# A change to a kernel

A Trainium2 kernel in raw Bass. Each change is traced through the code before it is run; then its result is given, and at the end why.

## The inputs

From the reference program:

~~~python
D_MODEL = 1024
BATCH = 1
SEQ = 256
DEPTH = 1
CTX_LEN = 256
GRID_W = 64
D_MIX = D_MODEL
RW_WIDTH = D_MIX // 2
RW_HEAD = 64
RW_HEADS = RW_WIDTH // RW_HEAD
DECAY_LORA = 64
AAA_LORA = 64
MLA_WIDTH = D_MIX - RW_WIDTH
MLA_HEADS = 8
QK_NOPE = 64
QK_ROPE = 32
QK_DIM = QK_NOPE + QK_ROPE
V_HEAD = MLA_WIDTH // MLA_HEADS
Q_LORA = 384
KV_LORA = 256
AXIS_DIM = QK_ROPE // 2
ROPE_THETA = 10000.0
Q_BLOCK = 128
NORM_EPS = 1e-6
LNX_EPS = 64e-5
ATTN_SCALE = QK_DIM ** -0.5
N_SHIFT = 3 * RW_WIDTH + 2 * DECAY_LORA + 2 * AAA_LORA
MLA_LAT = Q_LORA + KV_LORA + QK_ROPE
D_IN = N_SHIFT + RW_WIDTH + MLA_LAT + MLA_WIDTH
SPLITS = (N_SHIFT, N_SHIFT + RW_WIDTH, N_SHIFT + RW_WIDTH + MLA_LAT)
DEPTH_2 = 2
CHUNK = 64
N_META = 16
N_HEADS = 8
N_KV_HEADS = 2
HEAD_DIM = 128
KV_GROUP = N_HEADS // N_KV_HEADS
ATTN_WIDTH = N_HEADS * HEAD_DIM
IDX_HEADS = 8
IDX_DIM = 64
TOPK_MAX = 256
Q_BLOCK_2 = 64
RNN_WIDTH = D_MODEL
RNN_BLOCKS = 8
RNN_BLOCK_DIM = RNN_WIDTH // RNN_BLOCKS
def setup_inputs(seed=0):
    out = dict(first_inputs(seed))
    for name, value in second_inputs(seed + 1).items():
        if name != "x":
            out[name + "_2"] = value
    return out
def setup_inputs(seed=0):
    import zlib
    import numpy as np
    out = dict(_drawn_inputs(seed))
    spreads = {}
    factors = {'rw_w2': 7.85,
     'rw_a0': 3.393,
     'rw_kk': 3.256,
     'rw_ka': 3.158,
     'rw_lnx_g': 2.97,
     'rw_lnx_b': 4.525,
     'mla_q_norm_g': 8.0,
     'mla_kv_norm_g': 5.397,
     'mix_norm_g_2': 2.793,
     'q_norm_g_2': 8.0,
     'k_norm_g_2': 8.0,
     'rnn_ba_2': 8.0,
     'rnn_bx_2': 8.0,
     'conv_dw_b_2': 4.258,
     'conv_ln_g_2': 6.856,
     'conv_ln_b_2': 6.216,
     'ffn_norm_g_2': 4.344}
    for name, (base, spread) in spreads.items():
        noise = np.random.default_rng([zlib.crc32(name.encode()), seed]).standard_normal(out[name].shape)
        drawn = base * np.exp(spread * noise) if base else spread * noise
        out[name] = jnp.asarray(drawn.astype(out[name].dtype))
    for name, factor in factors.items():
        out[name] = (out[name] * factor).astype(out[name].dtype)
    return out
~~~

## The kernel

This version passes the check below. Parts that the changes do not touch are left out, as marked.

~~~python
from contextlib import ExitStack
import numpy as np
import concourse.bass as bass
from concourse import mybir
F32 = mybir.dt.float32
ALU = mybir.AluOpType
ACT = mybir.ActivationFunctionType
AX_X = mybir.AxisListType.X
P = 128
D = 1024
KD = D // P
TX = 256
T1 = 2 * TX
META = 16
# ... lines 15 to 17 left out
CH = 64
NCH = T1 // CH
# ... lines 20 to 74 left out
def place(spec, name):
    at = 0
# ... lines 77 to 81 left out
def over(ap, n):
    return ap.unsqueeze(1).broadcast_to((ap.shape[0], n, ap.shape[1]))
def along(ap, n):
    return ap.unsqueeze(2).broadcast_to((ap.shape[0], ap.shape[1], n))
def build(nc, x_h, const0_h, const1_h, const2_h, param1_h, param2_h, meta_h, w1_h, w2_h, out_h):
    with ExitStack() as ctx:
# ... lines 88 to 91 left out
        PS = ctx.enter_context(nc.psum_tensor("PS", [P, 8, 512], F32))
# ... lines 93 to 95 left out
        par = sb("par", [P, total(PARAM1)])
        par2 = sb("par2", [P, LAYERS, total(PARAM2)])
        H = sb("H", [P, KD, T2])
# ... lines 99 to 106 left out
        def cut(base, *shape):
            n = int(np.prod(shape))
            assert base + n <= ARENA, (base, n)
            return shaped(arena[:, base:base + n], *shape)
        def small(base, *shape):
            n = int(np.prod(shape))
            assert base + n <= 256, (base, n)
            return shaped(smalls[:, base:base + n], *shape)
        def const(buffer, spec, name, *shape):
# ... lines 116 to 125 stand in the diff
        restart = const(cst, CONST1, "restart")
        norm_g, ada_b = const(par, PARAM1, "norm_g"), const(par, PARAM1, "ada_b")
        c_in, mu = const(par, PARAM1, "c"), const(par, PARAM1, "mu", 2, 14)
        w0, a0 = const(par, PARAM1, "w0", 2, 4), const(par, PARAM1, "a0", 2, 4)
        kk_g, ka, rk = const(par, PARAM1, "kk"), const(par, PARAM1, "ka"), const(par, PARAM1, "rk")
        lnx_g, lnx_b = const(par, PARAM1, "lnx_g"), const(par, PARAM1, "lnx_b")
        mq_g, mkv_g, final_g = (const(par, PARAM1, n) for n in ("q_g", "kv_g", "final_g"))
# ... lines 133 to 143 left out
        BKF = cut(16640, 2, 4, NCH, 2, CH)
        low = cut(23808, 1024)
        FOLD = cst[:, total(CONST1) + 256:total(CONST1) + 288]
        SEL = FOLD[:, 0:2]
        SCW, ROWSG = shaped(cst[:, total(CONST1):total(CONST1) + 256], KD, 32), H[:, 4:8, META:T2]
# ... lines 149 to 156 left out
        SMS, SCAU = [cut(at, 3, 4, P) for at in (4096, 5632)], [cut(at, 2, TX) for at in (7168, 7680)]
        SCGE, STS = [cut(at, 2, TX) for at in (14080, 13568)], [cut(at, 4, TX) for at in (20736, 21760, 22784, 15616)]
        KR = USH[:, 0, :]
        TURNED = cut(37120, 512)
        LSQ, LSK = cut(28928, 3, TX), cut(29696, 2, T1)
        lent = ring[:, :, :].rearrange("p a b -> p (a b)")
# ... lines 163 to 171 stand in the diff
        AR, EX = [cut(at, 2, 4, 2, CH) for at in (14592, 37120, 10496)], cut(7936, 2, 4, CH)
        SC, MOD, G1 = small(0, KD, 2), small(16, 24, 2), small(64, KD, 2)
        C0, KA1, PC = small(80, 14), small(96, 4), small(100, 2, 4, NCH)
# ... lines 175 to 227 left out
        consts_in, consts1_in, params_in, x_in = (
            sem("consts_in"), sem("consts1_in"), sem("params_in"), sem("x_in"))
# ... lines 230 to 251 left out
        kk_sq, kk_sums, kk_var, kk_root = sem("kk_sq"), sem("kk_sums"), sem("kk_var"), sem("kk_root")
        pool_keys = sem("pool_keys")
        keys_ready, bon_in, bon_sums = sem("keys_ready"), sem("bon_in"), sem("bon_sums")
# ... lines 255 to 261 stand in the diff
        SCAN = [dict(zip(SCAN_COUNTS, zeroed[d * len(SCAN_COUNTS):])) for d in range(2)]
        SPENT = 2 * list(SCAN_COUNTS.values())
        pn_in, pn_mean, pn_sq, pn_var, pn_root, rw_ready = (
# ... lines 265 to 271 left out
        def halves(h):
            return slice(64 * h, 64 * h + 64)
        def by_chunk(ap):
            return ap.rearrange("p c (n t) -> p (c n) t", t=CH)
# ... lines 276 to 308 left out
        def keep_mla(act, j):
# ... lines 310 to 313 left out
            nc.scalar.activation(PTM[:, h % 2, :, P * t:P * t + P],
                                 PS[:, 6 + j % 2, :].rearrange("p (s q) -> p s q", s=4),
                                 ACT.Copy).then_inc(mpt_kept, 1)
        def mla_products(pe, h):
            pe.wait_ge(mpt_kept, 2 * h + 4)
            for j in range(2):
                if h:
                    pe.wait_ge(mo_kept, h - 1 + j)
                else:
                    pe.wait_ge(SCAN[j]["exps_made"], 1)
# ... lines 324 to 329 left out
        def mla_out(dve, h):
            dve.wait_ge(mo_made, h + 1)
            o = REST[halves(h % 2), 7 + h // 2, :]
            nc.vector.tensor_tensor(o, o, PS[halves(h % 2), h % 2, 0:TX], ALU.mult).then_inc(mo_kept, 1)
# ... lines 334 to 513 left out
        def sync_layers(sp):
# ... lines 515 to 526 left out
            for f in range(0, KD, 2):
                sp.wait_ge(L["h_added"], BASE[LAYERS - 1]["h_added"] + f + 2)
                sp.dma_start(out_h[:, f:f + 2, :], H[:, f:f + 2, META:T2]).then_inc(out_in, 16)
            sp.wait_ge(out_in, 16 * KD // 2)
        def tensor_layers(pe, l):
# ... lines 532 to 534 left out
            def sum_parts(src, bank, nw, done):
                mm(PS[:, bank, nw], ones, src[:, nw], start=True, stop=True).then_inc(done, 1)
# ... lines 537 to 566 left out
            def operands(j):
                src, halves_of = mix_source(j)
# ... lines 569 to 589 left out
            def plain(j, f, ks):
                w, src, nw = lslot(l, mix_slot(j), KD, 256), mix_source(j)[0], plain_tokens(l, j)
# ... lines 592 to 856 left out
        def scalar_layers(act, l):
# ... lines 858 to 861 left out
            def inverse_root(out, sums, n, done):
                a(out, sums, ACT.Ln, bias=EPSB, scale=1.0 / n)
                nc.scalar.drain()
                a(out, out, ACT.Exp, scale=-0.5).then_inc(done, 1)
            for k in range(KD if l else 0):
                act.wait_ge(L["h_added"], BASE[l - 1]["h_added"] + k + 1)
                a(GH[:, k, :], H[:, k, :], ACT.Identity, scale=q2l["mix_g"][:, k:k + 1]).then_inc(L["gained"], 1)
                a(SQ2[:, k, :], H[:, k, :], ACT.Square).then_inc(L["sq"], 1)
            a(L1, q2l["lam"], ACT.Abs)
            nc.scalar.drain()
# ... lines 872 to 883 left out
            for i in range(4):
                act.wait_ge(L["made"], B["made"] + i + 1)
                a(QIb[:, i, NQ], PS[:, i, NQ], ACT.Copy).then_inc(L["kept"], 1)
# ... lines 887 to 891 left out
            nc.scalar.drain()
# ... lines 893 to 901 left out
            def copy_a(j):
# ... lines 903 to 906 left out
                a(copies(j)[0][:, 0, 0:n], PS[:, 2 * (j % 2), 0:n], ACT.Copy).then_inc(L["copies"], 1)
            def copy_c(j):
                act.wait_ge(L["products"], B["products"] + PRODUCTS["c", j])
                n = width(j)
                a(copies(j)[0][:, 1, 0:n], PS[:, 2 * (j % 2), 0:n], ACT.Copy).then_inc(L["copies"], 1)
            def copy_g(j):
# ... lines 913 to 916 left out
                a(copies(j)[1][:, 0, 0:n], PS[:, 2 * (j % 2) + 1, n:2 * n], ACT.Copy).then_inc(L["copies"], 1)
            def copy_e(j):
                act.wait_ge(L["products"], B["products"] + PRODUCTS["e", j])
                n = width(j)
                a(copies(j)[1][:, 1, 0:n], PS[:, 2 * (j % 2), 0:n], ACT.Copy).then_inc(L["copies"], 1)
            def keep_d(j):
# ... lines 923 to 929 left out
                a(mix_to(l, j)[1], PS[:, 2 * (j % 2), 0:width(j)], ACT.Copy).then_inc(L["copies"], 1)
            def keep_plain(j, f):
# ... lines 932 to 935 left out
                a(plain_to(j, f)[:, nw], PS[:, 2 * (j % 2) + f, nw], ACT.Copy).then_inc(L["copies"], 1)
# ... lines 937 to 958 left out
            def open_gates(p):
                projected(act, l, CV_J[2 * p + 1])
                nc.scalar.drain()
                a(CVG[:, 2 * p:2 * p + 2, :], CVG[:, 2 * p:2 * p + 2, :], ACT.Sigmoid).then_inc(L["glu"], 1)
            def open_branch(to, j, done):
                projected(act, l, j - 1)
                nc.scalar.drain()
# ... lines 966 to 989 left out
            def keep_heads(r):
# ... lines 991 to 993 left out
                a(AT[:, 4 * g:4 * g + 4, first:first + rows], PS[:, 4, 0:4 * rows].rearrange("p (j q) -> p j q", j=4),
                  ACT.Copy).then_inc(L["o_kept"], 1)
# ... lines 996 to 1010 left out
            def gain(j, tiles=(0, 1)):
                for k in (2 * (j - WO_J) + f for f in tiles):
                    act.wait_ge(L["mixed"], B["mixed"] + k + 1)
                    a(GH[:, k, NQ], H[:, k, NQ], ACT.Identity, scale=q2l["ffn_g"][:, k:k + 1]).then_inc(L["gained"], 1)
                    a(SQ2[:, k, NQ], H[:, k, NQ], ACT.Square).then_inc(L["sq"], 1)
            for j in range(MIXES):
# ... lines 1017 to 1045 left out
                if j == 0:
                    nc.scalar.drain()
                    swap_halves(KSW, KIb, 32).then_inc(L["iswap2"], 1)
                if j == 1:
                    act.wait_ge(L["wi_made"], B["wi_made"] + 1)
                    a(WI.rearrange("p t h -> p (t h)"), PS[:, 4, 0:16], ACT.Copy).then_inc(L["wi_kept"], 1)
                if 2 <= j < 6:
                    rectify(j - 2)
                if j == 5:
                    projected(act, l, Q_J + 3)
                    nc.scalar.drain()
# ... lines 1057 to 1059 left out
                if j == 6:
                    projected(act, l, K_J)
                    nc.scalar.drain()
# ... lines 1063 to 1067 left out
                if j == 11:
                    nc.scalar.drain()
# ... lines 1070 to 1072 left out
                if j == V_J + 2:
                    for t, (_, rows) in enumerate(KT):
                        act.wait_ge(L["v_turned"], B["v_turned"] + t + 1)
                        a(Vb[0:rows, t, :], PS[0:rows, 4 + t, 0:256], ACT.Copy).then_inc(L["v_kept"], 1)
# ... lines 1077 to 1080 left out
                if j == 16:
                    act.wait_ge(L["coef"], B["coef"] + 1)
                    nc.scalar.drain()
# ... lines 1084 to 1094 left out
                if j == 19:
                    nc.scalar.drain()
# ... lines 1097 to 1146 left out
            for j in range(QUADS):
                act.wait_ge(L["quad_part"], B["quad_part"] + 3 * j + 1)
                a(CA[:, j % 2, 0:nh], regions(j, nh)[0], ACT.Copy).then_inc(L["quad_copied"], 1)
# ... lines 1150 to 1152 left out
            for fp in range(4):
                act.wait_ge(L["fold_made"], B["fold_made"] + 3 * fp + 1)
                a(CA[:, fp % 2, 0:nh], regions(fp, nh)[0], ACT.Copy).then_inc(L["fold_copied"], 1)
        def add_tiles(v, out, tiles, half):
            v.tensor_tensor(half, tiles[:, 0:4], tiles[:, 4:8], ALU.add)
            v.drain()
            v.tensor_tensor(half[:, 0:2], half[:, 0:2], half[:, 2:4], ALU.add)
            v.drain()
            return v.tensor_tensor(out, half[:, 0], half[:, 1], ALU.add)
        def weight_sums(e, w, to):
# ... lines 1163 to 1166 left out
            e.drain()
            e.tensor_tensor(to[:, 1], to[:, 0], a11, ALU.subtract)
            e.drain()
            return e.tensor_tensor(to[:, 3], a12, to[:, 1], ALU.subtract)
        def token_sums(e, even, odd, to, n0, n1):
# ... lines 1172 to 1175 left out
            e.drain()
            e.tensor_tensor(to[:, 1], odd[..., n1], to[:, 0], ALU.subtract)
            e.drain()
            return e.tensor_tensor(to[:, 3], odd[..., n0], to[:, 1], ALU.subtract)
        def vector_layers(dve, l):
            v = nc.vector
            tt, ts, stt = v.tensor_tensor, v.tensor_scalar, v.scalar_tensor_tensor
            dr = v.drain
# ... lines 1184 to 1214 left out
            if l == 0:
                dve.wait_ge(fn_sq, KD)
                add_tiles(v, SQF[:, META:T2], SQ1[:, :, 0:TX], SQ1[:, 0:4, 0:TX]).then_inc(fn_added, 1)
# ... lines 1218 to 1221 left out
            dve.drain().then_inc(L["lam_one"], 1)
# ... lines 1223 to 1241 left out
            if l == 0:
# ... lines 1243 to 1247 left out
                tt(MIX[:, META:T2], MIX[:, META:T2], RSF[:, META:T2], ALU.mult).then_inc(mix_in, 1)
# ... lines 1249 to 1394 left out
            for j in range(1, WO_J):
# ... lines 1396 to 1406 left out
                if j == CONV_SUM_J[l] + 3:
                    dve.wait_ge(L["conv_root"], B["conv_root"] + 1)
                    tt(CVG[:, :, NQ], CVG[:, :, NQ], over(TQ[:, 0, NQ], 8), ALU.mult).then_inc(L["conv_normed"], 1)
# ... lines 1410 to 1569 left out
        def pool_layers(pool, l):
# ... lines 1571 to 1581 left out
            def mix_sums(i):
# ... lines 1583 to 1589 left out
                g.drain()
                g.tensor_tensor(to[:, 1], to[:, 0], w11, ALU.subtract).then_inc(L["summed"], 1)
                g.drain()
                g.tensor_tensor(to[:, 2], w12, to[:, 1], ALU.subtract).then_inc(L["summed"], 1)
                g.tensor_tensor(w21, w11, w21, ALU.subtract).then_inc(L["summed"], 1)
            def back_halves(x, to, a, b, done):
                n = a.stop - a.start
                g.drain()
                g.tensor_tensor(to[:, 1, :, 0:n], x[:, :, 1, b], to[:, 0, :, 0:n], ALU.subtract)
                g.drain()
# ... lines 1600 to 1612 left out
            for p in range(FT // 2):
# ... lines 1614 to 1619 left out
                g.drain()
# ... lines 1621 to 1624 left out
        def heads(c):
            return slice(CH * c, CH * c + CH)
# ... lines 1627 to 1635 left out
        def chunk_sums(pe, n, banks):
            for q in range(4):
                for d in range(2):
                    c = chunk_at(d, n)
                    t = halves(c % 2)
                    last = nc.tensor.matmul(PS[:, banks[d], P * q:P * q + P], DT[t, d, c // 2, P * q:P * q + P], mask[t, d, :],
                                            start=True, stop=True)
                    if q == 3:
                        last.then_inc(SCAN[d]["sums_made"], 1)
        def chunk_exps(act, n, d, bank):
            S = SCAN[d]
            act.wait_ge(S["sums_made"], n + 1)
            sums = PS[:, bank, :].rearrange("p (c s t) -> p c s t", c=4, s=2)
            nc.scalar.activation(PC[:, d, :, chunk_at(d, n)], sums[:, :, 1, CH - 1 if d == 0 else 0], ACT.Exp, scale=-DECAY)
            nc.scalar.activation(AR[n % 3][:, d].rearrange("p c s t -> p (c s t)"), PS[:, bank, :], ACT.Exp, scale=-DECAY)
            nc.scalar.activation(EX[:, d], sums[:, :, 1, :], ACT.Exp, scale=DECAY).then_inc(S["exps_made"], 1)
        def prepare(dve, n, d):
            v, S, c = nc.vector, SCAN[d], chunk_at(d, n)
            dve.wait_ge(S["exps_made"], n + 1)
            ar = AR[n % 3][:, d]
            v.scalar_tensor_tensor(ar[:, :, 0, :], ar[:, :, 0, :], -1.0,
# ... lines 1657 to 1662 stand in the diff
            mm = nc.tensor.matmul
            each = [(q, h) for q in range(4) for h in range(2)]
            def first_products(n, d):
                S, c = SCAN[d], chunk_at(d, n)
                pe.wait_ge(S["prepared"], n + 1)
                pe.wait_ge(S["bk_ready"], n + 1)
                if n == 1:
                    pe.wait_ge(S["exps_made"], 2)
# ... lines 1671 to 1678 stand in the diff
                if (q, h) == (0, 0):
                    pe.wait_ge(S["prepared"], n + 1)
                    pe.wait_ge(S["bk_ready"], n + 1)
                    if n >= 2:
                        pe.wait_ge(S["s_kept"], n - 1)
                c, o = chunk_at(d, n), halves(h)
                last = mm(PS[halves(1 - h), 4 * d + 3, w * q:w * q + w], BKF[o, d, q, c, 1 - h, :],
                          AR[n % 3][o, d, q, :, :].rearrange("p s t -> p (s t)")[:, 0:w], start=True, stop=True)
                if (q, h) == (3, 1):
                    last.then_inc(S["b_made"], 1)
            def turn(n, d):
                S, c = SCAN[d], chunk_at(d, n)
                if n < NCH - 1:
                    pe.wait_ge(S["a_kept"], n + 2)
                    pe.wait_ge(S["first_masked"], n + 2)
                else:
                    pe.wait_ge(S["u_kept"], n)
                for q in range(4):
                    last = nc.tensor.transpose(PS[:, 4 * d + 2, P * q:P * q + P],
                                               BKF[:, d, q, c, :, :].rearrange("p s t -> p (s t)"), ident)
# ... lines 1699 to 1705 stand in the diff
                    pe.wait_ge(S["first_ready"], n + 1)
# ... lines 1707 to 1714 stand in the diff
                if (q, h) == (0, 0):
                    pe.wait_ge(S["p_kept"], 5 * n + l)
                    if l > 1:
# ... lines 1718 to 1725 stand in the diff
                o, S = halves(1 - h), SCAN[d]
                if (q, h) == (0, 0):
                    pe.wait_ge(S["b_kept"], min(m + 2, NCH))
                    if m:
                        pe.wait_ge(S["s_kept"], m)
                last = mm(PS[halves(h), 4 * d + 3, heads(q)], MKA[o, m % 2, d, q, :], VU[o, chunk_at(d, m), q, h, :],
# ... lines 1732 to 1734 left out
            def state_part(m, d, q, h):
                S = SCAN[d]
                if (q, h) == (0, 0):
                    pe.wait_ge(S["v_made"], m + 1)
                last = mm(PS[halves(h), 4 * d + 3, heads(q)], AR[m % 3][halves(h), d, q, 0, :],
                          ST[halves(h), m % 2, d, q, :], start=False, stop=q == 3)
                if (q, h) == (3, 1):
                    last.then_inc(S["rh_made"], 1)
            def output_product(n, d, q, h):
                S, c = SCAN[d], chunk_at(d, n)
# ... lines 1745 to 1747 left out
                last = mm(PS[halves(h), 4 * d + 1, heads(4 + q)], BKF[halves(h), d, q, c, h, :],
                          AR[n % 3][halves(h), d, q, 1, :], start=True, stop=True)
                if (q, h) == (3, 1):
                    last.then_inc(S["r_made"], 1)
            def right_sides(n):
                m = n - 1
                for d in range(2):
                    for q, h in each:
                        if m >= 1:
                            state_part(m, d, q, h)
                for d in range(2):
                    for q, h in each:
                        if 4 <= n < NCH:
                            output_product(n, d, q, h)
            def solve(m, d):
                S, par = SCAN[d], m % 2
                pe.wait_ge(S["t_kept"], m + 1)
                pe.wait_ge(S["exps_made"], min(m + 3, NCH))
# ... lines 1766 to 1773 stand in the diff
                S = SCAN[d]
                pe.wait_ge(S["u_kept"], m + 1)
                for q, h in each:
                    last = mm(PS[halves(h), 4 * d + 3, heads(4 + q)], BKN[:, m % 2, d, q, heads(h)],
                              VU[:, chunk_at(d, m), q, h, :], start=True, stop=True)
                last.then_inc(S["s_made"], 1)
            def output_value(m, d, q, h):
                S, o = SCAN[d], halves(1 - h)
                if (q, h) == (0, 0):
                    pe.wait_ge(S["r_kept"], min(m - 2, NCH // 2))
                last = mm(PS[halves(h), 4 * d + 1, heads(4 + q)], VU[o, chunk_at(d, m), q, h, :], MRK[o, m % 2, d, q, :],
# ... lines 1785 to 1787 left out
            def output(m, d, q, h):
                S, par, o = SCAN[d], m % 2, halves(h)
# ... lines 1790 to 1792 left out
                out = PS[o, 4 * d + 1, heads(4 + q)]
                mm(out, ST[o, par, d, q, :], AR[m % 3][o, d, q, 1, :], start=False, stop=False)
                last = mm(out, VU[o, chunk_at(d, m), q, h, :], MRB[o, par, d, q, :], start=False, stop=q == 3)
                if (q, h) == (3, 1):
                    last.then_inc(S["y_made"], 1)
            def growths(n, l):
                m = n - 1
                for d in range(2):
                    for q, h in each:
                        if n < NCH:
                            grow(n, l, d, q, h)
                        if l == 1 and m >= 0:
                            value(m, d, q, h)
                        if l == 4 and n < NCH - 1:
                            key_product(n + 1, d, q, h)
                        if l == 5 and m >= 4:
                            output_value(m, d, q, h)
            for d in range(2):
                first_products(0, d)
            for d in range(2):
                for q, h in each:
                    key_product(0, d, q, h)
            for n in range(NCH + 1):
                m = n - 1
                for l in range(1, 6):
# ... lines 1818 to 1820 left out
                    if l == 1 and n < NCH - 1:
                        if n:
                            for d in range(2):
                                pe.wait_ge(SCAN[d]["t_kept"], n)
# ... lines 1825 to 1843 left out
                    if l == 5 and m >= 4:
                        for d in range(2):
                            for q, h in each:
                                output(m, d, q, h)
        def scalar_scan(act):
            a = nc.scalar.activation
            def q4(bank):
                return bank.rearrange("p (q x) -> p q x", q=4)
# ... lines 1852 to 1864 stand in the diff
                a(RH[:, d], q4(PS[:, 4 * d + 3, 0:256]), ACT.Copy).then_inc(S["rh_kept"], 1)
            def keep_solved(m, d):
                S = SCAN[d]
                act.wait_ge(S["u_made"], m + 1)
                for h in range(2):
                    last = a(VU[halves(h), chunk_at(d, m), :, h, :], q4(PS[halves(h), 4 * d + 2, 0:256]), ACT.Copy)
                last.then_inc(S["u_kept"], 1)
            def keep_turned(n, d):
                S = SCAN[d]
                act.wait_ge(S["t_made"], n + 1)
                if n >= 2:
                    act.wait_ge(S["s_made"], n - 1)
                a(BKN[:, n % 2, d], q4(PS[:, 4 * d + 2, :]), ACT.Copy).then_inc(S["t_kept"], 1)
            for d in range(2):
                keep_first(0, d)
            for n in range(NCH + 1):
                m = n - 1
                for l in range(1, 6):
# ... lines 1883 to 1887 left out
                            chunk_exps(act, n + 1, d, 4 * d + 2)
                    if l == 2 and m >= 0:
                        keep_right_side(m, 1)
                        keep_solved(m, 0)
                    if l == 5 and n < NCH:
                        keep_turned(n, 0)
                    if l == 1 and m >= 0:
                        keep_right_side(m, 0)
                    if l == 2 and m >= 0:
                        keep_solved(m, 1)
# ... lines 1898 to 1901 left out
                    if l == 5 and m >= 4:
                        for d in range(2):
                            S, c = SCAN[d], chunk_at(d, m)
                            act.wait_ge(S["y_made"], m - 3)
                            a(YF[:, d, :, heads(c - 4)], q4(PS[:, 4 * d + 1, 256:512]), ACT.Copy).then_inc(S["y_kept"], 1)
        def pool_scan(pool):
            tt = nc.gpsimd.tensor_tensor
            def scale_keys(n, d):
                S, c = SCAN[d], chunk_at(d, n)
                pool.wait_ge(S["exps_made"], n + 1)
                bk = BKF[:, d, :, c, :, :]
                tt(bk, bk, EX[:, d].unsqueeze(2).broadcast_to((P, 4, 2, CH)), ALU.mult).then_inc(S["bk_ready"], 1)
            for d in range(2):
# ... lines 1915 to 1928 stand in the diff
                            pool.wait_ge(S["s_kept"], m)
                            tt(SP[:, d], ST[:, m % 2, d], along(PC[:, d, :, c], CH), ALU.mult).then_inc(S["sp_ready"], 1)
# ... lines 1931 to 1933 left out
        def vector_scan(dve):
            v = nc.vector
            tt, dr = v.tensor_tensor, v.drain
            def q4(bank):
                return bank.rearrange("p (q x) -> p q x", q=4)
            def part(bank, n, s):
                return q4(bank[:, 0:512 if n >= 4 else 256])[:, :, CH * s:CH * s + CH]
            def turned(n, l, d):
                S = SCAN[d]
                dve.wait_ge(S["z_ready"], 4 * n + l)
                z, w = (ZW[:, n % 2, d, i].rearrange("p q t -> p (q t)") for i in range(2))
                v.transpose(w, z).then_inc(S["w_ready"], 1)
            def first_mask(n, d):
                S = SCAN[d]
# ... lines 1948 to 1959 stand in the diff
                z, w = (ZW[:, n % 2, d, i].rearrange("p q t -> p (q t)") for i in range(2))
                v.transpose(z, w).then_inc(S["first_ready"], 1)
            def key_products(n, d):
                S = SCAN[d]
                dve.wait_ge(S["b_made"], n + 1)
                if n >= 2:
                    dve.wait_ge(S["v_made"], n - 1)
                last = tt(MKA[:, n % 2, d], part(PS[:, 4 * d + 3, :], n, 0), over(mask[:, d, 0:CH], 4), ALU.mult)
                if n >= 4:
                    if n >= 6:
                        dve.wait_ge(S["yv_made"], n - 5)
                    last = tt(MRK[:, n % 2, d], part(PS[:, 4 * d + 3, :], n, 1), over(mask[:, d, CH:P], 4), ALU.mult)
                last.then_inc(S["b_kept"], 1)
# ... lines 1973 to 1981 stand in the diff
                tt(MRB[:, n % 2, d], q4(PS[:, 4 * d + 1, 256:512]), over(mask[:, d, CH:P], 4), ALU.mult
                   ).then_inc(S["r_kept"], 1)
            def state(m, d):
                S, c = SCAN[d], chunk_at(d, m)
# ... lines 1986 to 1988 left out
                for q in range(4):
                    made, end, to = PS[:, 4 * d + 3, heads(4 + q)], PC[:, d, q, c:c + 1], ST[:, (m + 1) % 2, d, q, :]
# ... lines 1991 to 2030 left out
        def _(sp):
            sp.dma_start(par[:, 0:total(PARAM1)], param1_h).then_inc(params_in, 16)
            sp.dma_start(c0[:, :], const0_h).then_inc(consts_in, 16)
            sp.dma_start(XT, x_h).then_inc(x_in, 16)
            for n in range(R1):
# ... lines 2036 to 2042 left out
                if n == WIN + 1:
                    sp.dma_start(cst[:, 0:total(CONST1)], const1_h).then_inc(consts1_in, 16)
                    sp.dma_start(H[:, :, 0:META], meta_h).then_inc(consts2_in, 16)
# ... lines 2046 to 2051 left out
        def _(pe):
            mm = nc.tensor.matmul
            pe.wait_ge(consts_in, 16)
# ... lines 2055 to 2060 left out
            def gate_products(part):
                for c in (0, 1):
                    for d in range(2):
                        at = 512 + P * (2 * part + c)
# ... lines 2065 to 2183 left out
            for n in range(PLAIN_N, UQ):
                slot_wait(pe, n)
                for f in range(2):
# ... lines 2187 to 2195 left out
                    if i == 25:
                        pe.wait_ge(tile_kept, plain_made(23))
                        pe.wait_ge(kk_var, 1)
                        mm(PS[64:96, 6, :], FOLD, KR, start=True, stop=True).then_inc(tile_made, 1)
# ... lines 2200 to 2331 left out
        def _(act):
            a = nc.scalar.activation
            def inverse_root(out, sums, n, e, done):
                a(out, sums, ACT.Ln, bias=EPSN[:, e:e + 1], scale=1.0 / n)
                nc.scalar.drain()
# ... lines 2337 to 2349 left out
            for n in range(ADA, WIN):
# ... lines 2351 to 2354 left out
                a(ROWS[:, 256 * n:256 * n + 256], PS[:, n % 4, 0:256], ACT.Copy).then_inc(tile_kept, 1)
# ... lines 2356 to 2373 left out
            def copy_part(s, name, to):
                act.wait_ge(shift_products, shift_part(s, name))
                bank = PS[:, 2 * (s % 2) + 1, TX:T1] if name == "g" else PS[:, 2 * (s % 2), 0:TX]
                a(to, bank, ACT.Copy).then_inc(shift_copies, 1)
            for s, n in enumerate(SHIFTS):
                if n - 1 in GATE_N:
                    g = GATE_N.index(n - 1)
                    act.wait_ge(tile_made, WIN + g + 1)
                    a(ROWSG[:, g, :], PS[:, 4, 0:256], ACT.Copy).then_inc(tile_kept, 1)
# ... lines 2383 to 2403 left out
                if s == 5:
                    nc.scalar.drain()
                    a(KSS, KSS, ACT.Exp, scale=-0.5).then_inc(kk_root, 1)
            for i, (rows, width, dst, func) in WIN_TILES.items():
# ... lines 2408 to 2413 left out
                if i == 23:
                    act.wait_ge(keys_ready, 2)
                    nc.scalar.drain()
                    a(LSQ, REST[:, 4:7, :], ACT.Square)
                    a(LSK, KVL[:, 0:2, :], ACT.Square).then_inc(lat_sq, 1)
                if i == 24:
                    act.wait_ge(tile_made, KR_MADE)
                    a(KVL[64:96, 2, :], PS[64:96, 6, :], ACT.Copy).then_inc(tile_kept, 1)
# ... lines 2422 to 2435 left out
            keep_queries(1, halves(0), halves(1), 2).then_inc(mq_kept, 1)
# ... lines 2437 to 2441 left out
            for h in range(8):
                act.wait_ge(mk_made, h + 1)
                a(KM[0:64, h, :], PS[halves(h % 2), h % 4, :], ACT.Copy).then_inc(mk_kept, 1)
# ... lines 2445 to 2448 left out
            for t in range(4):
                act.wait_ge(mv_made, t + 1)
                a(VM[:, t, :], PS[:, t, :], ACT.Copy).then_inc(mv_kept, 1)
# ... lines 2452 to 2470 left out
            act.drain().then_inc(steps_over, 1)
# ... lines 2472 to 2475 left out
            for k in range(KD):
                act.wait_ge(x1_kept, k + 1)
                a(GH[:, k, META:T2], XT[:, k, TX:T1], ACT.Identity, scale=FM[:, k:k + 1]).then_inc(L["gained"], 1)
                a(SQ1[:, k, 0:TX], XT[:, k, TX:T1], ACT.Square).then_inc(fn_sq, 1)
                a(SQ2[:, k, META:T2], XT[:, k, TX:T1], ACT.Square, scale=final_g[:, k:k + 1]).then_inc(L["sq"], 1)
# ... lines 2481 to 2483 left out
        def _(pool):
            g = nc.gpsimd
            def shift_sums(s):
# ... lines 2487 to 2493 left out
                g.drain()
                g.tensor_tensor(to[:, 1], to[:, 0], w11, ALU.subtract).then_inc(shift_summed, 1)
                g.drain()
                g.tensor_tensor(to[:, 2], w12, to[:, 1], ALU.subtract).then_inc(shift_summed, 1)
                g.tensor_tensor(w21, w11, w21, ALU.subtract).then_inc(shift_summed, 1)
            for s in range(len(SHIFTS)):
                if s == 1:
                    pool.wait_ge(h_ready, TOKENS + 3)
                shift_sums(s)
# ... lines 2503 to 2512 stand in the diff
            for d in range(2):
                if d:
                    pool.wait_ge(shift_products, 49)
                for h in range(2):
                    o = halves(h)
                    g.tensor_tensor(slots_of(BKF[o, d], h).rearrange("p (b n) t -> p b n t", n=4),
                                    KK[o].rearrange("p b (n t) -> p b n t", t=CH),
                                    two(GATES[d])[o].rearrange("p b (n t) -> p b n t", t=CH), ALU.mult)
                g.drain().then_inc(pool_keys, 1)
            pool.wait_ge(keys_ready, 2)
            pool.wait_ge(shifted, shifted_of(9))
            for h in range(2):
                o = halves(h)
                g.tensor_tensor(KDS[o].rearrange("p c (n t) -> p c n t", t=CH), BKF[o, 0, :, 4:8, 1 - h, :],
                                BKF[o, 1, :, 4:8, 1 - h, :], ALU.add)
            g.drain()
            g.tensor_tensor(KDS, KDS, SH[:, 0:4, TX:T1], ALU.mult)
            g.drain()
            g.tensor_tensor(KDS, KDS, along(rk, TX), ALU.mult)
            g.drain().then_inc(bon_in, 1)
            pool_scan(pool)
            pool.drain().then_inc(steps_over, 1)
# ... lines 2535 to 2537 left out
        def _(dve):
            v = nc.vector
            tt, ts, stt = v.tensor_tensor, v.tensor_scalar, v.scalar_tensor_tensor
            dr = v.drain
# ... lines 2542 to 2550 left out
            dve.wait_ge(consts_in, 16)
# ... lines 2552 to 2641 left out
            for d in range(2):
                dve.wait_ge(gates_scaled, d + 1)
                for h in range(2):
                    o = halves(h)
                    last = tt(slots_of(BKF[o, d], 1 - h), by_chunk(GATES[d][o]), by_chunk(SH[o, 4:8, :]), ALU.mult)
                last.then_inc(keys_ready, 1)
            r = slice(64, 96)
# ... lines 2649 to 2661 left out
            v.tensor_copy(KM[r, :, :], over(KVL[r, 2, :], 8))
            dve.wait_ge(swap_made, 2)
            tt(TURNED.rearrange("p (h t) -> p h t", h=2), PS[:, 4, :].rearrange("p (h t) -> p h t", h=2), over(msin, 2),
               ALU.mult).then_inc(lat_normed, 1)
            tt(QM[r, :, :], QM[r, :, :], over(mcos[r], 8), ALU.mult)
            dr()
            dve.wait_ge(lat_root, 2)
            tt(QM[r, :, :], QM[r, :, :], PM[r, :, :].rearrange("p i (h t) -> p (i h) t", h=2), ALU.add).then_inc(roped, 1)
            for i in range(17):
                if i < 16:
                    dve.wait_ge(ms_made, i + 1)
                    if i == 2:
                        dve.wait_ge(gate_rows, 1)
                        tt(MOD[:, 16:24, :], PS[:, 7, 0:16].rearrange("p (m c) -> p m c", c=2), along(ada_b[:, 16:24], 2),
# ... lines 2676 to 2694 left out
            dve.drain().then_inc(steps_over, 1)
# ... lines 2696 to 2721 left out
            tt(GH[:, :, 0:META], H[:, :, 0:META], along(q2[0]["mix_g"], META), ALU.mult).then_inc(fm_ready, 1)
# ... lines 2723 to 2765 left out
def columns(a):
    a = np.asarray(a)
    return a.reshape(-1, P).T
# ... lines 2769 to 2774 left out
def layout_first(v):
    par = {"norm_g": columns(v["norm_g"]), "ada_b": columns(v["ada_b"]),
# ... lines 2777 to 2790 left out
def layout_layer(v, l):
    g = lambda n: v[n + "_2"][l]
    par = {"mix_g": columns(g("mix_norm_g")), "q_g": columns(g("q_norm_g")), "k_g": columns(g("k_norm_g")),
# ... lines 2794 to 2800 left out
    at = np.cumsum([0, 1024, 256, 256, 512, 64, 8, 1024, 1024, 2048, 3072])
# ... lines 2802 to 2835 left out
~~~

## The check

Each version is built for the chip and then run in the instruction-level simulator with its race detector on. The run must end, and the outputs must be finite and agree with the reference within bounds. A version can fail by a data race, a semaphore race, a deadlock, NaN or inf, wrong values, a read of memory that it has not written, or a refusal by the build. The simulator fills memory that was never written with NaN and refuses most reads of bytes that still belong to an earlier tile.

## Change 1, to the kernel above

~~~diff
--- before.py
+++ after.py
@@ -116,10 +116,7 @@
             at, n = place(spec, name)
             return shaped(buffer[:, at:at + n], *(shape or (n,)))
         ident, ones = const(c0, CONST0, "ident"), const(c0, CONST0, "ones")
-        def level_mask(d, l):
-            i = 6 * d + l
-            return H[:, i // 4, META + CH * (i % 4):META + CH * (i % 4) + CH]
-        eye = H[:, 3, META:META + CH]
+        LEVEL_MASKS = [H[:, d, META:META + 5 * 32].rearrange("p (l t) -> p l t", t=32) for d in range(2)]
         blk, perm32 = const(cst, CONST1, "blk"), const(cst, CONST1, "perm32")
         mcos, msin = const(cst, CONST1, "mcos"), const(cst, CONST1, "msin")
         mask, lev = const(cst, CONST1, "mask", 2, 128), const(cst, CONST1, "lev", 6, CH)
@@ -163,9 +160,9 @@
         def lend(i, *shape):
             return shaped(lent[:, 512 * i:512 * i + int(np.prod(shape))], *shape)
         VU = lend(0, NCH, 4, 2, CH)
-        XL = [lend(at, 2, 4, CH) for at in range(8, 12)] + [cut(38144, 2, 4, CH)]
-        ZW = lend(12, 2, 2, 2, 4, CH)
-        AS, RH, P1 = cut(11520, 2, 4, CH), cut(12032, 2, 4, CH), cut(38656, 2, 2 * CH)
+        XL = [lend(at, 2, 4, 32) for at in range(8, 12)]
+        ZW, ZO = lend(12, 2, 2, 2, 4, 32), lend(14, 2, 2, 4, 32)
+        AS, RH, P1 = [cut(at, 2, 4, CH) for at in (11520, 38144)], cut(12032, 2, 4, CH), cut(38656, 2, 2 * CH)
         BKN = cut(24832, 2, 2, 4, 128)
         MKA, MRB, MRK = cut(26880, 2, 2, 4, CH), cut(27904, 2, 2, 4, CH), cut(28928, 2, 2, 4, CH)
         ST, SP = cut(29952, 2, 2, 4, CH), cut(7424, 2, 4, CH)
@@ -255,7 +252,7 @@
         steps_over, vt_made, vt_kept = sem("steps_over"), sem("vt_made"), sem("vt_kept")
         zeroed = [sem(f"zeroed{i}") for i in range(70)]
         SCAN_COUNTS = dict(
-            a_made=NCH, a_kept=NCH, first_masked=NCH, first_ready=NCH, b_made=NCH, b_kept=NCH, t_made=NCH, t_kept=NCH, xl_ready=5 * NCH, z_ready=4 * NCH,
+            a_made=NCH, a_kept=NCH, first_masked=NCH, first_ready=NCH, b_made=NCH, b_kept=NCH, t_made=NCH, t_kept=NCH, xl_ready=4 * NCH, z_ready=4 * NCH,
             p_made=5 * NCH, p_kept=5 * NCH, dz_made=5 * NCH, first_summed=NCH, w_ready=4 * NCH, bk_ready=NCH, v_made=NCH, rh_made=NCH - 1, rh_kept=NCH, yv_made=NCH // 2,
             u_made=NCH, u_kept=NCH, s_made=NCH - 1, s_kept=NCH - 1, sp_ready=NCH - 2, y_made=NCH // 2,
             y_kept=NCH // 2, r_made=NCH // 2, r_kept=NCH // 2, zf_ready=NCH, sums_made=NCH, exps_made=NCH, prepared=NCH)
@@ -1657,6 +1654,12 @@
                                    KK[:, c // 4:8:2, CH * (c % 4):CH * (c % 4) + CH], ALU.mult, ALU.mult)
             v.tensor_tensor(ar[:, :, 1, :], ar[:, :, 1, :], SH[:, 0:4, heads(c)], ALU.mult).then_inc(S["prepared"], 1)
         GROWN = (1, 0)
+        def quad_of(h, b):
+            return slice(64 * h + 32 * b, 64 * h + 32 * b + 32)
+        def near(d):
+            return slice(32, 64) if d == 0 else slice(0, 32)
+        def far(d):
+            return slice(0, 32) if d == 0 else slice(32, 64)
         def columns(w, l, s):
             return w.rearrange("p (a s b) -> p a s b", s=2, b=1 << l)[:, :, s, :]
         def tensor_scan(pe):
@@ -1671,8 +1674,12 @@
                 elif n:
                     pe.wait_ge(S["u_kept"], n - 1)
                 for q, h in each:
-                    a, b, o = AR[n % 3][halves(h), d, q, 0, :], BKF[halves(h), d, q, c, h, :], halves(h)
-                    last = mm(PS[o, 4 * d + 2, heads(q)], a, b, start=True, stop=True)
+                    a, b = AR[n % 3][halves(h), d, q, 0, :], BKF[halves(h), d, q, c, h, :]
+                    for i in range(2):
+                        both = i != d
+                        to = heads(q) if both else slice(CH * q + near(d).start, CH * q + near(d).stop)
+                        last = mm(PS[quad_of(h, i), 4 * d + 2, to], a[:, 32 * i:32 * i + 32],
+                                  b if both else b[:, 32 * i:32 * i + 32], start=True, stop=True)
                 last.then_inc(S["a_made"], 1)
             def key_product(n, d, q, h):
                 w, S = P if n >= 4 else CH, SCAN[d]
@@ -1699,7 +1706,8 @@
                 last.then_inc(S["t_made"], 1)
             def level(n, l, d):
                 S = SCAN[d]
-                pe.wait_ge(S["xl_ready"], 5 * n + l)
+                if l < 5:
+                    pe.wait_ge(S["xl_ready"], 4 * n + l)
                 if l > 1:
                     pe.wait_ge(S["z_ready"], 4 * n + l - 1)
                 else:
@@ -1707,8 +1715,15 @@
                     if n:
                         pe.wait_ge(S["zf_ready"], n)
                 for q, h in each:
-                    last = mm(PS[halves(h), 4 * d, 32 * q:32 * q + 32], XL[l - 1][halves(h), d, q, :],
-                              columns(ZW[halves(h), n % 2, d, 0, q, :], l, GROWN[d]), start=True, stop=True)
+                    if l < 5:
+                        for i in range(2):
+                            o = quad_of(h, i)
+                            last = mm(PS[o, 4 * d, 16 * q:16 * q + 16], XL[l - 1][o, d, q, :],
+                                      columns(ZW[o, n % 2, d, 0, q, :], l, GROWN[d]), start=True, stop=True)
+                    else:
+                        o = quad_of(h, 1 - d)
+                        last = mm(PS[quad_of(h, d), 4 * d, 32 * q:32 * q + 32], AS[n % 2][o, d, q, far(d)],
+                                  ZW[o, n % 2, d, 0, q, :], start=True, stop=True)
                 last.then_inc(S["p_made"], 1)
             def grow(n, l, d, q, h):
                 S = SCAN[d]
@@ -1718,8 +1733,10 @@
                         pe.wait_ge(S["w_ready"], 4 * n + l - 1)
                     else:
                         pe.wait_ge(S["first_summed"], n + 1)
-                last = mm(PS[halves(h), 4 * d, 256 + 32 * q:288 + 32 * q], ZW[halves(h), n % 2, d, 1, q, :],
-                          P1[halves(h), d, 32 * q:32 * q + 32], start=True, stop=True)
+                for i in range(2) if l < 5 else (d,):
+                    o, w = quad_of(h, i), 16 if l < 5 else 32
+                    last = mm(PS[o, 4 * d, 256 + w * q:256 + w * q + w], ZW[o, n % 2, d, 1, q, :],
+                              P1[o, d, w * q:w * q + w], start=True, stop=True)
                 if (q, h) == (3, 1):
                     last.then_inc(S["dz_made"], 1)
             def value(m, d, q, h):
@@ -1766,8 +1783,12 @@
                 pe.wait_ge(S["zf_ready"], m + 1)
                 pe.wait_ge(S["rh_kept"], m + 1)
                 for q, h in each:
-                    last = mm(PS[halves(h), 4 * d + 2, heads(q)], ZW[halves(h), par, d, 0, q, :], RH[halves(h), d, q, :],
-                              start=True, stop=True)
+                    o, other = quad_of(h, d), quad_of(h, 1 - d)
+                    mm(PS[other, 4 * d + 2, heads(q)], ZW[other, par, d, 0, q, :], RH[other, d, q, :],
+                       start=True, stop=False)
+                    mm(PS[o, 4 * d + 2, heads(q)], ZW[o, par, d, 0, q, :], RH[o, d, q, :], start=True, stop=True)
+                    last = mm(PS[other, 4 * d + 2, heads(q)], ZO[o, par, d, q, :], RH[o, d, q, :],
+                              start=False, stop=True)
                     if (q, h) == (3, 1):
                         last.then_inc(S["u_made"], 1)
             def state_step(m, d):
@@ -1852,13 +1873,12 @@
             def keep_first(n, d):
                 S = SCAN[d]
                 act.wait_ge(S["a_made"], n + 1)
-                if n:
-                    act.wait_ge(S["xl_ready"], 5 * n)
-                a(AS[:, d], q4(PS[:, 4 * d + 2, 0:256]), ACT.Copy).then_inc(S["a_kept"], 1)
+                a(AS[n % 2][:, d], q4(PS[:, 4 * d + 2, 0:256]), ACT.Copy).then_inc(S["a_kept"], 1)
             def keep_product(n, l, d):
                 S = SCAN[d]
                 act.wait_ge(S["p_made"], 5 * n + l)
-                a(P1[:, d], PS[:, 4 * d, 0:128], ACT.Copy).then_inc(S["p_kept"], 1)
+                w = 64 if l < 5 else 128
+                a(P1[:, d, 0:w], PS[:, 4 * d, 0:w], ACT.Copy).then_inc(S["p_kept"], 1)
             def keep_right_side(m, d):
                 S = SCAN[d]
                 act.wait_ge(S["rh_made"] if m else S["v_made"], m if m else 1)
@@ -1915,14 +1935,15 @@
                 scale_keys(0, d)
             for n in range(NCH):
                 m = n - 1
-                for l in range(1, 6):
+                for l in range(1, 5):
                     for d in range(2):
                         S = SCAN[d]
                         if l == 1:
                             pool.wait_ge(S["a_kept"], n + 1)
                         if n:
                             pool.wait_ge(S["p_made"], 5 * (n - 1) + l)
-                        tt(XL[l - 1][:, d], AS[:, d], over(level_mask(d, l), 4), ALU.mult).then_inc(S["xl_ready"], 1)
+                        tt(XL[l - 1][:, d], AS[n % 2][:, d, :, near(d)], over(LEVEL_MASKS[d][:, l, :], 4), ALU.mult
+                           ).then_inc(S["xl_ready"], 1)
                     if l == 2 and 1 <= m < NCH - 1:
                         for d in range(2):
                             S, c = SCAN[d], chunk_at(d, m)
@@ -1948,12 +1969,12 @@
                 dve.wait_ge(S["a_kept"], n + 1)
                 if n >= 2:
                     dve.wait_ge(S["u_made"], n - 1)
-                tt(ZW[:, n % 2, d, 1], q4(PS[:, 4 * d + 2, 0:256]), over(level_mask(d, 0), 4), ALU.mult
+                tt(ZW[:, n % 2, d, 1], q4(PS[:, 4 * d + 2, 0:256])[:, :, near(d)], over(LEVEL_MASKS[d][:, 0, :], 4), ALU.mult
                    ).then_inc(S["first_masked"], 1)
             def first_inverse(n, d):
                 S, w = SCAN[d], ZW[:, n % 2, d, 1]
                 dve.wait_ge(S["first_masked"], n + 1)
-                tt(w, w, over(eye, 4), ALU.add).then_inc(S["first_summed"], 1)
+                tt(w, w, over(FOLD, 4), ALU.add).then_inc(S["first_summed"], 1)
             def first_turned(n, d):
                 S = SCAN[d]
                 dve.wait_ge(S["first_summed"], n + 1)
@@ -1973,9 +1994,13 @@
             def grown(n, l, d):
                 S = SCAN[d]
                 dve.wait_ge(S["dz_made"], 5 * n + l)
-                z = columns(ZW[:, n % 2, d, 0].rearrange("p q t -> p (q t)"), l, GROWN[d])
-                dz = PS[:, 4 * d, 256:384].rearrange("p (a b) -> p a b", b=1 << l)
-                tt(z, z, dz, ALU.add).then_inc(S["z_ready"] if l < 5 else S["zf_ready"], 1)
+                if l < 5:
+                    z = columns(ZW[:, n % 2, d, 0].rearrange("p q t -> p (q t)"), l, GROWN[d])
+                    dz = PS[:, 4 * d, 256:320].rearrange("p (a b) -> p a b", b=1 << l)
+                    tt(z, z, dz, ALU.add).then_inc(S["z_ready"], 1)
+                else:
+                    v.tensor_copy(ZO[:, n % 2, d].rearrange("p q t -> p (q t)"), PS[:, 4 * d, 256:384]
+                                  ).then_inc(S["zf_ready"], 1)
             def output_part(n, d):
                 S = SCAN[d]
                 dve.wait_ge(S["r_made"], n - 3)
@@ -2503,10 +2528,11 @@
                 if s == 1:
                     pool.wait_ge(consts1_in, 16)
                     for d in range(2):
-                        for l in range(6):
-                            g.tensor_tensor(level_mask(d, l), lev[:, l, :], mask[:, 1 - d, 0:CH], ALU.mult)
-                    pool.wait_ge(consts_in, 16)
-                    g.tensor_tensor(eye, ident[:, 0:CH], ident[:, CH:P], ALU.add)
+                        for i in range(4):
+                            o, at = slice(32 * i, 32 * i + 32), slice(32 * (i % 2), 32 * (i % 2) + 32)
+                            g.drain()
+                            g.tensor_tensor(LEVEL_MASKS[d][o], lev[o, 0:5, at], over(mask[o, 1 - d, at], 5), ALU.mult)
+                    g.drain()
             g.drain()
             pool.wait_ge(dir_ready, 1)
             pool.wait_ge(lora_kept, 4)
~~~

### Trace

1. The hunks in order.
- Masks: `level_mask`/`eye` become `LEVEL_MASKS[d]`, [128,5,32] in `H[:, d, 16:176]`.
- Buffers: `XL` has four entries of 256 columns. `ZW` is 1024 columns (slots 12-13) and `ZO` 512 (slot 14). `AS` is a pair at 11520 and 38144.
- Counts: `xl_ready` goes from 5·NCH to 4·NCH.
- Helpers: `quad_of`, `near`, `far`.
- `first_products`: 32-row outputs in bank 4d+2.
- `level`/`grow`: 32×32 tiles in bank 4d, with level 5 going across quadrants.
- `solve`: three matmuls per (q,h) into bank 4d+2, one with `start=False`.
- ScalarE: `keep_first` loses its wait, and `keep_product` narrows.
- Pool: levels 1-4 only.
- VectorE: `first_mask`, `first_inverse` with `FOLD`, and `grown`, which copies into `ZO` at level 5.
- Mask build: quadrant by quadrant, with the `consts_in` wait gone.

2. Masks. For i=0..3 the rows are 32i..32i+31 and the columns are `32*(i%2)` on, so each quadrant gets the diagonal block of `lev` times `mask[1-d]`. Shapes are [32,5,32] on all three operands. The two drains and Pool's later `bk_ready` put the writes before `first_products`, hence before `a_kept` and before the mask reads. The removed `consts_in` wait served only `ident`, which this block no longer reads. This closes.

3. Does `FOLD` stand in for the old eye? Its writer is among the left-out lines. `mm(PS[64:96, 6, :], FOLD, KR, ...)` sums 128 partitions into 32, and `SEL = FOLD[:, 0:2]` picks two rows out of each group. Both uses fit four stacked 32×32 identities, which is what the diagonal of 32-wide blocks needs. The PE read it well before the scan. Nothing printed contradicts it.

4. Space. `XL` fills half of each of slots 8-11. `ZW` takes 2·2·2·4·32 = 1024 columns and `ZO` takes 512, so they end where the old 2048-column `ZW` had already reached, or sooner. `AS[1]` covers 38144..38656, exactly the old fifth `XL`, and `P1` starts at 38656. No overlap.

5. `first_products`. For d=0, i=0 writes b's columns 0:32 to columns 32:64, and i=1 writes all 64. The diagonal block then sits in `near(0)` = 32:64 for both row blocks, and the off-diagonal one in `far(0)` = 0:32 of block 1. For d=1, i=0 is the full one, the diagonal is at 0:32 and the far block at 32:64. The layout agrees with `XL`, `first_mask` and level 5.
Is the unwritten far part of block d read? `keep_first` copies all 256 columns, that part included. Banks 2 and 6 were filled earlier, by `PS[:, t, :]` for t=2 and by the `PS[:, 6 + j % 2, :]` tiles. Those values are old but written, and no product uses them.

6. `AS` reuse without the old `xl_ready` wait. Chunk 2 writes `AS[0]`, last read by chunk 0's `XL` and level 5. `first_products(2)` waits `u_kept` ≥ 1, which follows `solve(0)`, which waits `zf_ready` ≥ 1, which follows grow 5 and level 5. Levels 1-4 waited on `xl_ready` too. The same chain holds for n=7 with `u_kept` ≥ 6. This closes.

7. Counts. Pool increments four times per chunk, and `level` waits `4*n+l` only for l<5. The last such wait is 4·7+4 = 32 = 4·NCH. Pool's refill waits `p_made` ≥ 5(n-1)+l, so level l of the previous chunk has read that `XL`. `z_ready` stays at 4 per chunk and `zf_ready` at 1. No stuck count.

8. Algebra. `ZW[...,1]` is Z and `ZW[...,0]` is its transpose. `v.transpose` works in 32×32 blocks, which now match a quadrant exactly. Levels 1-4 give (Z X Z)ᵀ in 16 columns per q, and 64 columns match `256:320`. Level 5, d=0: `AS[block 1, far]` gives A21ᵀ Z22ᵀ in block 0. Grow gives Z11ᵀ A21ᵀ Z22ᵀ in block 0, so `ZO[o]` as lhsT yields Z21·RH1 in block 1. `solve` is arithmetically right. The negative sign is already in `ar` (`-1.0`), so level 5 needs no sign from its mask if the masks are 0/1.

9. `grown` at level 5 copies all partitions of `PS[:, 4*d, 256:384]`, although only quadrants d are fresh. Banks 0 and 4 held earlier data, and `solve` reads only `ZO[o]` with o = quad d. `ZO` is double-buffered: the VectorE wait on `u_made` ≥ n-1 in `first_mask` precedes its rewrite. This closes.

10. Row tiles in bank 4d. At level 5 the output quadrant d is written from row tile 1-d, while level and grow 4 wrote it from row tile d. The wait `z_ready` ≥ 4n+4 stands between, since it follows `dz_made`. Grow 5, back from row tile d, waits `p_kept` ≥ 5n+5. Both switches are separated by a semaphore.

11. Row tiles in `solve`. For d=0, h=0, q=0: o = 0:32 and other = 32:64. The first matmul has rows 32:64 and output `PS[32:64, 2, 0:64]`. The second has rows 0:32 and output 0:32. The third has rows 0:32 and output `PS[32:64, 2, 0:64]`, `start=False`. The first and third are therefore different row tiles, (32,32) and (0,32), writing one bank and quadrant at the very same columns.
Does anything order them? The waits, `zf_ready` and `rh_kept` among them, are before the loop, and there is none inside it. The Trainium skill's PSUM page says that different row tiles cannot access the same bank at once, that software must synchronise them, and that two such writes into one bank × quadrant raise PSUM_COLLISION at four or more columns. Here there are 64.

12. Does PE program order close it? The TensorE page says that matmuls start and complete in order, but also that matmuls on distinct row groups run concurrently, about 4 ns apart. Start order therefore does not prevent overlap. With 64 columns streaming per matmul, one 64-column matmul on another row tile between them does not separate them.

13. How do the older parts switch row tiles? `value` writes `PS[halves(h), 4d+3]` from `halves(1-h)`. `state_part` then adds from `halves(h)`, and first does `pe.wait_ge(S["v_made"], m + 1)`, a PE wait on a PE increment. `output_value` waits `r_kept` after `output_product`; the wait before `output` is left out. The visible switches have waits of that kind, and `solve` has none.

14. Is the accumulation itself sound otherwise? The second matmul's `start=True` clears only quadrant o, and the first clears `other`, so the third would add onto the right partial. The only defect is the unordered pair, repeated for every (q,h) and chunk.

15. Forecast. Masks, layouts, counts and buffer reuse close. What remains is the first and third matmuls of `solve`: two row tiles writing one PSUM bank and quadrant with no wait between, first met at m=0. The likely first failure is a PSUM conflict reported as a data race. The residual doubt is whether the race detector treats TensorE's own order as enough.

Verdict before the run: it fails with a data race (chance of passing: 33 in 100).

### Result

The version failed with a data race.

~~~text
PsumBankConflict: PSUM bank conflict (core 0): PE WRITE(PS) and the earlier PE WRITE(PS) both use PSUM bank 2, partitions 32-63, and nothing orders them: the earlier instruction is PE instruction #1209 and engine PE is only synchronized with PE instructions through #1175. PSUM collision: two Tensor Engine matmuls from different row tiles (stationary operands at SBUF partitions 32 and 0, tiling mode 32x32) write the same PSUM bank quadrant (partitions 32-63 and 32-63) without ordering. The PE array runs different row tiles of one tiling mode concurrently; on trn2 this is NRT error 1004 (PSUM_COLLISION) at 4 or more fp32 columns per matmul and silently wrong sums at 1-2 columns.
Prior Instruction I-2041 :  PE Matmult wait:S[zeroed18]>=1 out=[dt.float32@PS_set+132096:[[4096, 32], [1, 64]]] in=[dt.float32@arena_set+1265408:[[39168, 32], [1, 64]], dt.float32@ring_set+268288:[[8192, 32], [1, 32]]] start_tensor_calc=True stop_tensor_calc=False tile_size=(32, 32) tile_position=(32, 32) 
Current Instruction I-2043 :  PE Matmult out=[dt.float32@PS_set+132096:[[4096, 32], [1, 64]]] in=[dt.float32@arena_set+12032:[[39168, 32], [1, 64]], dt.float32@ring_set+7168:[[8192, 32], [1, 32]]] start_tensor_calc=False stop_tensor_calc=True tile_size=(32, 32) tile_position=(0, 32) 
~~~

## Trying a fix

Step 11 found this fault: #1209 is the third matmul of `solve` at m=0, d=0, row tile 0, against I-2041, the first, row tile 32. Splitting the passes puts one wait between them; `start` must then stay at q == 0, lest later clears erase partials.

~~~diff
--- before.py
+++ after.py
@@ -256,5 +256,6 @@
             p_made=5 * NCH, p_kept=5 * NCH, dz_made=5 * NCH, first_summed=NCH, w_ready=4 * NCH, bk_ready=NCH, v_made=NCH, rh_made=NCH - 1, rh_kept=NCH, yv_made=NCH // 2,
             u_made=NCH, u_kept=NCH, s_made=NCH - 1, s_kept=NCH - 1, sp_ready=NCH - 2, y_made=NCH // 2,
-            y_kept=NCH // 2, r_made=NCH // 2, r_kept=NCH // 2, zf_ready=NCH, sums_made=NCH, exps_made=NCH, prepared=NCH)
+            y_kept=NCH // 2, r_made=NCH // 2, r_kept=NCH // 2, zf_ready=NCH, sums_made=NCH, exps_made=NCH, prepared=NCH,
+            near_made=NCH)
         SCAN = [dict(zip(SCAN_COUNTS, zeroed[d * len(SCAN_COUNTS):])) for d in range(2)]
         SPENT = 2 * list(SCAN_COUNTS.values())
@@ -1786,8 +1787,12 @@
                     o, other = quad_of(h, d), quad_of(h, 1 - d)
                     mm(PS[other, 4 * d + 2, heads(q)], ZW[other, par, d, 0, q, :], RH[other, d, q, :],
-                       start=True, stop=False)
-                    mm(PS[o, 4 * d + 2, heads(q)], ZW[o, par, d, 0, q, :], RH[o, d, q, :], start=True, stop=True)
+                       start=q == 0, stop=False)
+                    last = mm(PS[o, 4 * d + 2, heads(q)], ZW[o, par, d, 0, q, :], RH[o, d, q, :], start=True, stop=True)
+                last.then_inc(S["near_made"], 1)
+                pe.wait_ge(S["near_made"], m + 1)
+                for q, h in each:
+                    o, other = quad_of(h, d), quad_of(h, 1 - d)
                     last = mm(PS[other, 4 * d + 2, heads(q)], ZO[o, par, d, q, :], RH[o, d, q, :],
-                              start=False, stop=True)
+                              start=False, stop=q == 3)
                     if (q, h) == (3, 1):
                         last.then_inc(S["u_made"], 1)
~~~

The third matmuls now start after a count that follows every diagonal product, so no two row tiles meet in a quadrant. Only q == 0 clears the written-bits of `other`; the later diagonal products find clear bits and overwrite, and the third ones add. The new name makes 34 per direction, 68 of the 70 `zeroed`. It shifts the d=1 semaphores, and left-out users of `zeroed` and `SPENT` likely follow the dictionary. That is the main risk. Chance of passing: 77 in 100.

The patched version passed the check.

The try misnames one instruction: in the message #1209 is the earlier instruction, I-2041, the first matmul of `solve`, and the third is the current one, I-2043. The run confirms that one wait per `solve` call, counted by `near_made`, orders the two passes, and that `start=q == 0` keeps the partial sums right; the patched version was not run on a chip. The patch cures the fault. In each `solve` call every cross product of the direction now waits for all its diagonal ones. The forecast's view of left-out users of `zeroed` and `SPENT` was a guess; the pass fits it.

## Why change 1 failed

The deciding rule is in the Trainium skill's PSUM page: software must order writes of different row tiles into one bank and quadrant. Program order on TensorE does not do so.

Before the change, `solve` wrote each output once, from the single row tile `halves(h)`, so no second tile met it.

A chip should be expected to fail too: the page measures error 1004 at four or more columns, and these write 64. This version was not run on a chip.

The trace in hindsight. The forecast was right. Step 11 decided it, step 12 rightly refused program order as protection, and step 15 named the first trip, m=0.

Step 14 is false in "The only defect is the unordered pair": the third matmul of one q and the first of the next q, at the same h, also write one bank and quadrant from different row tiles, with no wait between. The patched version mends this as well, since every diagonal product comes before the wait.

The result settles the doubt left in step 15: the detector does not accept TensorE's own order between different row tiles of one tiling mode that write one PSUM bank and quadrant. Step 3 on `FOLD` rested on left-out lines; the patched version still adds it in `first_inverse` and passes, which supports the reading. Step 13 leaned on the unprinted increment of `v_made`.

To carry over. When a change splits matmuls over row tiles of the array, compare the stationary operands' start partitions for every pair of writes of one tiling mode into one PSUM bank and quadrant, at the same columns or not, and require that a wait or an explicit drain orders the two wherever the row tiles differ. If a repair regroups the matmuls, recount which `start=True` clears the written-bits of partial sums still open.
